# A change to a kernel

A Trainium2 kernel in raw Bass. Each change is traced through the code before it is run; then its result is given, and at the end why.

## The inputs

From the reference program:

~~~python
D_MODEL = 2048
BATCH = 1
SEQ = 256
DEPTH = 1
DEC_BATCH = 8
DEC_SEQ = 1
PAST_LEN = 2048
PAGE_SIZE = 128
D_MIX = D_MODEL
D_HGRN = D_MIX // 2
HGRN_DK = 128
HGRN_DV = 128
HGRN_HEADS = D_HGRN // HGRN_DV
D_FORGET = HGRN_HEADS * HGRN_DK
D_POOL = D_MIX - D_HGRN
POOL_WINDOWS = (2, 4, 8, 16)
N_POOL = len(POOL_WINDOWS)
D_PG = D_POOL // N_POOL
POOL_BUF = max(POOL_WINDOWS) - 1
D_IN = 2 * D_FORGET + 2 * D_HGRN + D_POOL
D_FF = -(-(8 * D_MODEL) // (3 * 256)) * 256
PLE_DIM = 256
CHUNK = 16
EPS = 1e-6
kernel_name = "hymba_hgrn2_multiscale_pool_decoder"
_drawn_inputs = setup_inputs
def setup_inputs(seed: int = 0) -> dict:
    key = jax.random.key(seed)
    ks = jax.random.split(key, 20)
    f32 = jnp.float32
    def nrm(k, shape, scale):
        return jax.random.normal(k, shape, f32) * scale
    def gain(k, shape):
        return 1.0 + 0.02 * jax.random.normal(k, shape, f32)
    return {
        'x_prompt': nrm(ks[0], (BATCH, SEQ, D_MODEL), 1.0),
        'x_sample': nrm(ks[1], (DEC_BATCH, DEC_SEQ, D_MODEL), 1.0),
        'state_hgrn': nrm(ks[2], (DEPTH, DEC_BATCH, HGRN_HEADS, HGRN_DK, HGRN_DV), 0.5),
        'state_pool': nrm(ks[3], (DEPTH, DEC_BATCH, POOL_BUF, D_POOL), 1.0),
        'p_prompt': nrm(ks[4], (DEPTH, BATCH, SEQ, PLE_DIM), 1.0),
        'p_sample': nrm(ks[5], (DEPTH, DEC_BATCH, DEC_SEQ, PLE_DIM), 1.0),
        'g_mix': gain(ks[6], (DEPTH, D_MODEL)),
        'w_in': nrm(ks[7], (DEPTH, D_MODEL, D_IN), D_MODEL ** -0.5),
        'lb_logits': nrm(ks[8], (DEPTH, D_FORGET), 0.5),
        'g_head': gain(ks[9], (DEPTH, HGRN_DV)),
        'w_pool': nrm(ks[10], (DEPTH, N_POOL, D_PG, D_PG), D_PG ** -0.5),
        'pool_scale': gain(ks[11], (DEPTH, D_POOL)),
        'w_out': nrm(ks[12], (DEPTH, D_MIX, D_MODEL), D_MIX ** -0.5),
        'g_ffn': gain(ks[13], (DEPTH, D_MODEL)),
        'w_gate_up': nrm(ks[14], (DEPTH, D_MODEL, 2 * D_FF), D_MODEL ** -0.5),
        'w_down': nrm(ks[15], (DEPTH, D_FF, D_MODEL), D_FF ** -0.5),
        'w_ple': nrm(ks[16], (DEPTH, PLE_DIM, D_MODEL), PLE_DIM ** -0.5),
        'g_ple': gain(ks[17], (DEPTH, D_MODEL)),
        'w_ple_gate': nrm(ks[18], (DEPTH, D_MODEL, D_MODEL), D_MODEL ** -0.5),
        'g_final': gain(ks[19], (D_MODEL,)),
    }
def setup_inputs(seed=0):
    import zlib
    import numpy as np
    out = dict(_drawn_inputs(seed))
    spreads = {}
    factors = {'g_head': 7.106, 'pool_scale': 5.444, 'g_ffn': 4.746, 'g_ple': 7.438, 'g_final': 2.91}
    for name, (base, spread) in spreads.items():
        noise = np.random.default_rng([zlib.crc32(name.encode()), seed]).standard_normal(out[name].shape)
        drawn = base * np.exp(spread * noise) if base else spread * noise
        out[name] = __import__('jax').numpy.asarray(drawn.astype(out[name].dtype))
    for name, factor in factors.items():
        out[name] = (out[name] * factor).astype(out[name].dtype)
    return out
~~~

## The kernel

This version passes the check below. Parts that the changes do not touch are left out, as marked.

~~~python
from contextlib import ExitStack
import numpy as np
import concourse.bass as bass
from concourse import mybir
ALU = mybir.AluOpType
ACT = mybir.ActivationFunctionType
F32 = mybir.dt.float32
F16 = mybir.dt.float16
U8 = mybir.dt.uint8
P = 128
D = 2048
KT = D // P
# ... lines 13 to 15 left out
HEADS = 8
DK = 128
PAIRS = HEADS // 2
QUADS = HEADS // 4
# ... lines 20 to 28 left out
TPG = COLS // P
RAW_SLOTS = 4
HL_SLOTS = 8
# ... lines 32 to 44 left out
for _name, _n in VEC_ROWS:
    VEC_AT[_name] = (sum(n for _, n in VEC_ROWS[:len(VEC_AT)]), _n)
NVEC = sum(n for _, n in VEC_ROWS)
class Stage:
    def __init__(self, prev, groups, bpg, closed=False, vstep=None, after_pad=0, dmas=1,
                 narrow=False, by_block=False, tpg=TPG):
        self.dmas, self.narrow = dmas, narrow
# ... lines 52 to 63 left out
        self.a_end = self.a0 + (0 if by_block else (TPG - 1) * (closings - narrow))
# ... lines 65 to 84 left out
    def one_tile(self, i):
        return self.narrow and isinstance(i, int) and i == self.groups - 1
    def tile_done(self, i, n, j=0):
        if self.one_tile(i):
            return "used", self.block(i, 2 * n + 1) + 1
        if n == TPG - 1:
            return "used", self.block(i, j if self.closed else self.bpg - 1) + 1
        return "acc_done", (j if self.closed else i) * (TPG - 1) + (self.a0 + n + 1)
S_IN = Stage(None, 10, 8)
OUT_GROUPS = D // COLS
S_OUT_O, S_OUT_P = [], []
for _ in range(OUT_GROUPS - 1):
    S_OUT_O.append(Stage(S_OUT_O[-1] if S_OUT_O else S_IN, 1, 4))
S_POOL = Stage(S_OUT_O[-1], 1, 2, closed=True)
S_OUT_O.append(Stage(S_POOL, 1, 4))
for _ in range(OUT_GROUPS):
# ... lines 101 to 105 left out
S_GATE = Stage(S_DOWN, 4, 8, after_pad=1, narrow=True)
# ... lines 107 to 113 left out
IN_BLOCKS = S_IN.b_end
QUAD_AT = (17, 41)
# ... lines 116 to 138 left out
MIX_BLOCKS = [(S_IN, b // 8, b % 8) for b in range(IN_BLOCKS)]
# ... lines 140 to 147 left out
for _b in range(MIX_END):
    if _b == PT_AT:
        JOBS += [(f"pt_{k}", "dve") for k in range(2)]
    for _c in range(QUADS):
        _r = _b - QUAD_AT[_c]
        if _r == 0:
            JOBS += [(f"dg_{_c}_{a}", "dve") for a in range(2)]
        elif _r in range(2, 16, 2):
            JOBS += [(f"lv_{_c}_{_r // 2 - 1}", "dve")]
# ... lines 157 to 166 left out
    for _p in range(PAIRS):
# ... lines 168 to 170 left out
        elif _r in (2, 4):
            JOBS += [(f"ou_{_p}_{_r - 2 + j}", "dve") for j in range(2)]
# ... lines 173 to 176 left out
    if _b in U_LAST_AT:
        JOBS += [(f"ut_{U_LAST_AT.index(_b)}", "act")]
    if _b == OSS_AT:
        JOBS += [("oss", "dve")]
    if _b in O_MIX_AT:
        JOBS += [(f"ot_{O_MIX_AT.index(_b)}", "dve")]
JOBS += [("hs", "dve"), ("hb", "dve"), ("es", "dve")]
Y_GROUPS = (range(0, 4), range(4, 8), range(8, 12))
Y_AT = (1, 3, 5)
# ... lines 186 to 191 left out
SUMS_BEHIND, LAST_TURNS_BEHIND, JOBS_BEHIND = 30, 8, 6
JOB = {name: n for n, (name, _) in enumerate(JOBS)}
# ... lines 194 to 197 left out
def drained_value(n):
    return sum(e == JOBS[n][1] for _, e in JOBS[:n + 1])
def drain_of(name):
    return JOBS[JOB[name]][1], drained_value(JOB[name])
def build(nc, io):
    with ExitStack() as ctx:
# ... lines 204 to 209 left out
        hi, lo = (hl[:, n, :].rearrange("p (s c) -> p s c", s=HL_SLOTS) for n in range(2))
# ... lines 211 to 215 left out
        n_hi = nrm[:, 0:KT * TOK // 2].bitcast(F16).rearrange("p (k t) -> p k t", t=TOK)
        n_lo = nrm[:, KT * TOK // 2:].bitcast(F16).rearrange("p (k t) -> p k t", t=TOK)
# ... lines 218 to 311 left out
        idle16 = hi[:, HL_SLOTS - 1, 0:TOK]
# ... lines 313 to 328 left out
        hi_done, lo_done, used = sem("hi_done"), sem("lo_done"), sem("used")
# ... lines 330 to 338 left out
        const_ready, idle_ready, xq_ready, ns_ready = sem("const_ready"), sem("idle_ready"), sem("xq_ready"), sem("ns_ready")
        xs_ready, ns_hi = sem("xs_ready"), sem("ns_hi")
# ... lines 341 to 361 left out
        named = {"used": used, "acc_done": acc_done}
# ... lines 363 to 369 left out
        def late_bank(n, cols):
            return n if cols is LATE_COLS else n - LATE_TILES[0]
        def wait_tile(eng, st, i, n, j=0):
# ... lines 373 to 381 left out
        def _(sp):
# ... lines 383 to 399 left out
            def one_tile(w):
                return lambda i, j: w[:, 8 * (j % 2):8 * (j % 2) + 8, (i * TPG + j // 2) * P:(i * TPG + j // 2 + 1) * P]
# ... lines 402 to 405 left out
            for i in range(S_IN.groups):
                for j in range(8):
                    load(S_IN, i, j, std(w_in)(IN_COLS[i], j), first=i == 0 and j < RAW_SLOTS)
# ... lines 409 to 432 left out
            for j in range(8):
                load(S_GATE, S_GATE.groups - 1, j, one_tile(w_gate)(S_GATE.groups - 1, j))
# ... lines 435 to 446 left out
            sp.wait_ge(sf_out, 16 * QUADS)
# ... lines 448 to 450 left out
        def _(pool):
# ... lines 452 to 467 left out
            pool.wait_ge(ns_hi, 1)
            nc.gpsimd.tensor_tensor(n_lo[:, :, SEQ:TOK], xs_n, n_hi[:, :, SEQ:TOK], ALU.subtract).then_inc(ns_ready, 1)
# ... lines 470 to 512 left out
            for k in range(1, KT, 2):
                pool.wait_ge(n_hi_ready, KT + k + 1)
                pool.wait_ge(xn_ready, X_SCALED + k + 1)
                nc.gpsimd.tensor_tensor(n_lo[:, k, :], ntmp(k), n_hi[:, k, :], ALU.subtract).then_inc(n_odd, 1)
        @block.scalar
        def _(act):
            def split(st, i, j, half=0):
                act.wait_ge(landed[st.raw_slot(j)], 16 * st.landed(i, j))
                b = st.block(i, j)
                if not (isinstance(b, int) and b < HL_SLOTS):
                    act.wait_ge(used, b - st.hl_before(i, j) + 1)
                nc.scalar.activation(hi[:, st.hl_slot(j, half), :], raw[:, st.raw_slot(j), :], ACT.Copy,
                                     scale=WSCALE).then_inc(hi_done, 1)
            def gates(st, i, ns, c, j=0, reuse=False):
                for n in ns:
# ... lines 528 to 530 left out
                    if st is S_IN and IN_KIND[i] == "f":
# ... lines 532 to 535 left out
                        continue
                    nc.scalar.activation(gate_t[:, n, :], acc[:, n, 0:TOK], ACT.Sigmoid, scale=c).then_inc(gate_ready, 1)
            def group(st, i, evac, nxt=None, between=None, done=AHEAD, late=0):
                for j in range(done, st.bpg):
                    split(st, i, j)
                    if between and j == AHEAD + 1:
                        between()
                if nxt is None:
                    for j in range(AHEAD - late):
                        split(st, i + 1, j)
                else:
                    for j in range(min(AHEAD, nxt.bpg)):
                        split(nxt, 0, j)
                evac()
                for j in range(AHEAD - late, AHEAD):
                    split(st, i + 1, j)
            def wait_job(name):
                act.wait_ge(job_done, job_value(name))
            act.dma_start(ident[:], io["c_ident"]).then_inc(id_in, 16)
            act.dma_start(x_smp, io["x_sample"][:, 0, :]).then_inc(x_in[2], 16)
            act.wait_ge(const_ready, 1)
            nc.scalar.activation(rs[:], ss[:], ACT.Sqrt)
            for a in range(2):
                act.wait_ge(x_in[a], 16)
                if a:
                    act.wait_ge(sq_ready, a)
                nc.scalar.activation(junk[:, 0:HALF_D], x_tok[:, a, 0:HALF_D], ACT.Square, accum_out=sq_act[:, a:a + 1])\
                    .then_inc(sq_ready, 1)
            act.wait_ge(sq_sum, 2)
            nc.scalar.activation(rs10, sq_both, ACT.Sqrt, scale=1.0 / D, bias=eps_t[:]).then_inc(rstd_ready, 1)
            act.wait_ge(job_done, job_value("vec"))
            vec_ps = wrk[:, JOB["vec"] % JOB_BANKS, 0:NVEC]
            nc.scalar.activation(gm8[:], vec_ps[:, 0:KT], ACT.Copy, scale=NSCALE).then_inc(gm_ready, 1)
            nc.scalar.activation(vec[:], vec_ps, ACT.Copy).then_inc(drained["act"], 1)
            split(S_IN, 0, 0)
            act.wait_ge(rs0_ready, 1)
            def x_scaled(c):
                cols = slice(X_CUTS[c], X_CUTS[c + 1])
                nc.scalar.activation(xn_tok[:, 1, cols], x_tok[:, 1, cols], ACT.Copy, scale=rs10[:, 1:2]).then_inc(xn_act, 1)
            act.wait_ge(xs_ready, 1)
            nc.scalar.activation(n_hi[:, :, SEQ:TOK], xs_n, ACT.Copy).then_inc(ns_hi, 1)
# ... lines 577 to 586 stand in the diff
                    nc.scalar.activation(gate_t[:, 3, 0:8], lbt[:, 0, :], ACT.Sigmoid)
                wait_job(f"n1_{k}")
                nc.scalar.activation(n_hi[:, k, 0:SEQ], wrk[:, JOB[f"n1_{k}"] % JOB_BANKS, 0:SEQ], ACT.Copy,
                                     scale=gm8[:, k:k + 1]).then_inc(n_hi_ready, 1)
            def evict_in(i):
                if i in IN_GATED:
                    if i in (3, 6):
                        act.wait_ge(acc_free, TPG * i)
                    gates(S_IN, i, range(TPG), C_N)
                    return
                dst = v_all if IN_KIND[i] == "v" else u_all
                for n in range(TPG):
                    wait_tile(act, S_IN, i, n)
                    if IN_KIND[i] == "v":
                        head, tail, smp = pieces(v_all[:, TPG * IN_HALF[i] + n, :])
                        nc.scalar.activation(head, acc[:, n, 0:P], ACT.Copy, scale=C_N)
                        nc.scalar.activation(backwards(tail), acc[:, n, P:SEQ], ACT.Copy, scale=C_N)
                        nc.scalar.activation(smp, acc[:, n, SEQ:TOK], ACT.Copy, scale=C_N).then_inc(acc_free, 1)
                        continue
                    nc.scalar.activation(dst[:, TPG * IN_HALF[i] + n, :], acc[:, n, 0:TOK], ACT.Copy, scale=C_N)\
                        .then_inc(acc_free, 1)
            def pack_keys(c, l):
                if l == 0:
                    act.wait_ge(acc_free, TPG * (3 * c + 2))
                    if c:
                        wait_job(f"lv_{c - 1}_{LEVELS - 2}")
                        act.wait_ge(drained["act"], drain_of(f"o_{2 * c - 1}")[1])
                else:
                    act.wait_ge(lev_ready, 16 * c + 2 * l + 1)
                    wait_job(f"lv_{c}_{l - 1}")
                k = k_all[:, 4 * c:4 * c + 4, 0:SEQ].rearrange("p h (a n s k) -> p a h n s k", a=2, s=2, k=1 << l)
                to = k_pack.rearrange("p h (n s k) -> p h n s k", s=2, k=1 << l)
                for a in range(2):
                    last = nc.scalar.activation(to[:, :, :, a], k[:, a, :, :, a], ACT.Copy)
                last.then_inc(packed, 1)
            def quad_part(c, r):
                if r in range(0, 14, 2):
# ... lines 624 to 687 left out
            for b in range(MIX_END):
                st, i, j = MIX_BLOCKS[b]
                if st is S_IN and j == 7:
                    evict_in(i)
                if st is S_POOL:
                    pooled(j)
                if st in S_OUT_P and j == 3 and st is not S_OUT_P[-1]:
                    square_h(S_OUT_P.index(st))
                if b + AHEAD > len(EARLY_SPLITS):
                    split(*MIX_BLOCKS[b + AHEAD])
                for c in range(QUADS):
                    quad_part(c, b - QUAD_AT[c])
                for p in range(PAIRS):
                    sample_part(p, b - SAMPLE_AT[p])
                if b in U_LAST_AT:
                    n = U_LAST_AT.index(b)
# ... lines 704 to 717 left out
                if b in O_MIX_AT:
                    mix_high(O_MIX_AT.index(b))
# ... lines 720 to 722 left out
            for j in range(4):
# ... lines 724 to 732 left out
                for k in ((), range(0, 2), range(2, 6), range(6, KT))[j]:
                    if k in FFN_SPLITS:
                        split(S_FFN0, 0, 3 + FFN_SPLITS.index(k))
                    act.wait_ge(xn_ready, X_SCALED + k + 1)
                    nc.scalar.activation(n_hi[:, k, :], ntmp(k), ACT.Copy).then_inc(n_hi_ready, 1)
# ... lines 738 to 746 left out
            def ffn_group(i, nxt, i_nxt):
# ... lines 748 to 751 left out
                act.wait_ge(used, S_FFN.block(i, 3) + 1)
# ... lines 753 to 756 left out
                act.wait_ge(used, S_FFN.block(i, 7) + 1)
# ... lines 758 to 761 left out
            def next_high(i):
                act.wait_ge(h_ready, i + 1)
                at = bass.ds(i * 2, 2)
                nc.scalar.activation(n_hi[:, at, :], h_all[:, at, :], ACT.Copy, scale=HSCALE).then_inc(nh_ready, 1)
            def down_group(i, half, nxt, first=False):
# ... lines 767 to 775 left out
                for j in range(AHEAD):
                    if nxt is S_DOWN:
# ... lines 778 to 780 left out
                if not first:
                    act.wait_ge(used, S_DOWN.block(i, S_DOWN.bpg - 1) + (1 if nxt is S_DOWN else 0))
# ... lines 783 to 829 left out
        def _(dve):
# ... lines 831 to 839 left out
            def split(st, i, j, half=0):
                dve.wait_ge(hi_done, st.block(i, j) + 1)
                stt(lo[:, st.hl_slot(j, half), :], raw[:, st.raw_slot(j), :], WSCALE, hi[:, st.hl_slot(j, half), :],
                    ALU.mult, ALU.subtract).then_inc(lo_done, 1)
            def group(st, i, evac, nxt=None, between=None, done=AHEAD, late=0):
                later = [(st, i, j) for j in range(done, st.bpg)]
                later += [(st, i + 1, j) for j in range(AHEAD - late)] if nxt is None else \
# ... lines 847 to 882 left out
            def half_squares(a):
                dve.wait_ge(x_in[a], 16)
                x = x_tok[:, a, HALF_D:]
                link(nc.vector.tensor_tensor_reduce(junk[:, HALF_D:], x, x, 1.0, 0.0, ALU.mult, ALU.add, sq_dve[:, a:a + 1]))
            half_squares(0)
            wait_job("xs")
            x_s = h_all[:, :, SEQ:TOK]
            link(drain(nc.vector.tensor_copy(x_s, bank("xs")[:, 0:KT * NSAMP].rearrange("p (k b) -> p k b", b=NSAMP)), "xs"))
            link(tt(xs_sq, x_s, x_s, ALU.mult))
            nc.vector.reduce_sum(xs_ssq, xs_sq.rearrange("p k b -> p b k"), axis=mybir.AxisListType.X).then_inc(xq_ready, 1)
            half_squares(1)
            dve.wait_ge(sq_ready, 2)
            tt(sq_both[:, 0:2], sq_act, sq_dve, ALU.add).then_inc(sq_sum, 1)
            wait_job("xq")
            nc.vector.tensor_copy(sq_both[:, 2:], bank("xq")[:, 0:NSAMP]).then_inc(sq_sum, 1)
            dve.wait_ge(sq_sum, 2)
            link(drain(ts(ss10, sq_both, 1.0 / D, EPS, ALU.mult, ALU.add), "xq"))
            dve.wait_ge(rstd_ready, 1)
            nc.vector.reciprocal(rs10, rs10).then_inc(mean_ready, 1)
            dve.wait_ge(mean_ready, 1)
            def v(name):
                at, n = VEC_AT[name]
                return vec[:, at:at + n]
            newton(rs10, ss10, nt10).then_inc(rs0_ready, 1)
            dve.wait_ge(rs0_ready, 1)
            def x_scaled(a, c):
                cols = slice(X_CUTS[c], X_CUTS[c + 1])
                ts(xn_tok[:, a, cols], x_tok[:, a, cols], rs10[:, a:a + 1], None, ALU.mult).then_inc(xn_ready, 1)
            def vectors():
                ts(gf8[:], v("g_ffn"), NSCALE, None, ALU.mult)
                ts(gh8[:], v("g_head"), NSCALE, None, ALU.mult)
                ts(ps8[:], v("pool_scale"), NSCALE * C_N, None, ALU.mult)
                tt(lbt[:, 0, :], v("lb_logits"), v("lb_logits"), ALU.subtract).then_inc(const_ready, 1)
            for a in range(2):
                x_scaled(a, 0)
            split(S_IN, 0, 0)
# ... lines 919 to 930 stand in the diff
                drain(stt(n_lo[:, k, 0:SEQ], bank(f"n1_{k}")[:, 0:SEQ], gm8[:, k:k + 1], n_hi[:, k, 0:SEQ],
                          ALU.mult, ALU.subtract), f"n1_{k}")
            def constants():
                dve.wait_ge(rstd_ready, 2)
                dve.wait_ge(c_in, 32)
                nc.vector.tensor_copy(ident16[:], ident[:])
                nc.vector.tensor_copy(masks[:, 0:P], ident[:])
                for l in range(LEVELS - 2):
                    for a in range(2):
                        at, n = P + 2 * (P - (P >> l)) + a * (64 >> l), 64 >> l
                        last = nc.vector.reduce_sum(masks_f[:, at:at + n],
                                                    ident[:].rearrange("p (n s k) -> p n s k", s=2, k=1 << l)[:, :, a],
                                                    axis=mybir.AxisListType.X)
                link(last)
                nc.vector.tensor_copy(masks[:, P:], masks_f[:, P:]).then_inc(masks_ready, 1)
                link(nc.vector.reciprocal(lbt[:, 2, :], lbt[:, 1, :]))
                link(tt(lbt[:, 2, :], lbt[:, 1, :], lbt[:, 2, :], ALU.mult))
                link(tt(lbt[:, 0, :], lbt[:, 2, :], lbt[:, 2, :], ALU.subtract))
                link(ts(lbt[:, 3, :], lbt[:, 0, :], -1.0, 1.0, ALU.mult, ALU.add))
                link(ts(nomlb[:], lbt[:, 3, :], -1.0, None, ALU.mult))
            def ple_tokens():
                for k in range(2):
                    wait_job(f"pt_{k}")
                    link(ts(pt_hi[:, k, :], bank(f"pt_{k}")[:, 0:TOK], NSCALE, None, ALU.mult))
                    drain(stt(pt_lo[:, k, :], bank(f"pt_{k}")[:, 0:TOK], NSCALE, pt_hi[:, k, :],
                              ALU.mult, ALU.subtract), f"pt_{k}")
            def one(x, i, n=0):
                return x[:, bass.ds(i * TPG + n, 1)]
            def tile_of(x, i, n):
                return one(x, i, n).rearrange("p a t -> p (a t)")
            def evict_in(i):
                if i not in IN_GATED:
                    return
                gate0, at = IN_GATED.index(i) * TPG, TPG * IN_HALF[i]
                for n in range(TPG):
                    dve.wait_ge(gate_ready, gate0 + n + 1)
# ... lines 967 to 980 left out
            def level(c, l):
                hs, size = slice(4 * c, 4 * c + 4), 1 << l
                q, k, f = (halves(x[:, hs, 0:SEQ], l) for x in (q_all, k_all, f_all))
                wait_job(f"lv_{c}_{l}" if l < LEVELS - 1 else f"cr_{c}")
# ... lines 985 to 1000 left out
            def pair_states(p, bs):
                for h in range(2):
                    dve.wait_ge(state_in[h], 16 * (p + 1))
                for bb in bs:
                    name = f"ou_{p}_{bb}"
# ... lines 1006 to 1025 left out
            def take_diagonal(c):
# ... lines 1027 to 1030 left out
                for a in range(2):
                    wait_job(f"dg_{c}_{a}")
                    drain(nc.vector.copy_predicated(scores[:, a], masks[:, 0:P].unsqueeze(1).to_broadcast([P, 4, P]),
                                                    bank(f"dg_{c}_{a}").rearrange("p (h t) -> p h t", h=4)), f"dg_{c}_{a}")
            def take_scores(c, l):
                name = f"lv_{c}_{l}"
                dve.wait_ge(drained["dve"], drain_of(f"lv_{c}_{l - 1}" if l else f"dg_{c}_1")[1])
# ... lines 1038 to 1059 left out
            def quad_rest(c, r):
                if r == 1:
                    take_diagonal(c)
                elif r in range(2, 16, 2):
                    level_total(c, r // 2 - 1)
                elif r in range(3, 17, 2):
                    take_scores(c, (r - 3) // 2)
# ... lines 1067 to 1117 left out
                         m_hi[:, 2 * j:2 * j + 2, 0:SEQ], ALU.subtract), f"ot_{j}")
            def sample_mix(c):
                hs = slice(4 * c, 4 * c + 4)
                link(stt(o_smp[:, hs], o_smp[:, hs], gh8[:, 0:1], sg_all[:, hs, SEQ:TOK], ALU.mult, ALU.mult))
                link(nc.vector.tensor_copy(m_hi[:, hs, SEQ:TOK], o_smp[:, hs]))
                tt(m_lo[:, hs, SEQ:TOK], o_smp[:, hs], m_hi[:, hs, SEQ:TOK], ALU.subtract).then_inc(mix_ready, 1)
            def pooled(j):
                for n in range(TPG):
                    k = TPG * j + n
                    dve.wait_ge(mix_hi, PAIRS + k + 1)
                    stt(m_lo[:, 8 + k, :], acc[:, n, 0:TOK], ps8[:, k:k + 1], m_hi[:, 8 + k, :],
                        ALU.mult, ALU.subtract).then_inc(acc_free, 1)
            def out_tiles(st, i):
                for n in range(TPG):
                    wait_tile(dve, st, 0, n)
                    h = h_all[:, i * TPG + n, :]
                    stt(h, acc[:, n, 0:TOK], C_N, h, ALU.mult, ALU.add).then_inc(acc_free, 1)
            def out_sums(i):
                for n in range(TPG):
                    dve.wait_ge(hsq_ready, i * TPG + (n + 1))
                    dve.wait_ge(out_chain, i * TPG + (TPG + n))
                    tt(h_ssq, h_ssq, gate_t[:, n, :], ALU.add).then_inc(out_chain, 1)
            for b in range(MIX_END):
                st, i, j = MIX_BLOCKS[b]
                if st is S_IN and j == 7:
                    evict_in(i)
                if st in S_OUT_O and j == 3:
                    if st is S_OUT_O[0]:
                        dve.wait_ge(x_ready, KT // 2)
                    out_tiles(st, S_OUT_O.index(st))
                if st is S_POOL:
                    pooled(j)
                    if j == 1:
                        split(*MIX_BLOCKS[b - 1 + AHEAD])
                if st in S_OUT_P and j == 3 and st is not S_OUT_P[-1]:
                    dve.wait_ge(acc_free, st.tile(0, 0))
                    out_tiles(st, S_OUT_P.index(st))
# ... lines 1155 to 1164 stand in the diff
                    constants()
                if b == PT_AT:
                    ple_tokens()
                if b in (24, 48):
                    sample_halves(b // 24 - 1)
                if b == BUF_AT:
                    wait_job("sb")
                    drain(nc.vector.tensor_copy(sb_sum[:].rearrange("p k b -> p (k b)"), bank("sb")[:, 0:64]), "sb")
                if b == U_LAST_AT[1]:
                    sample_windows()
                if b in WINDOW_AT:
                    window(WINDOW_AT.index(b))
                if b == RMS_AT:
                    dve.wait_ge(drained["act"], drain_of(f"o_{PAIRS - 1}")[1])
                    link(ts(ss_o[:], ss_o[:], 1.0 / P, EPS, ALU.mult, ALU.add))
                    nc.vector.reciprocal(rs_o[:], ss_o[:]).then_inc(mean_ready, 1)
                if b == ROOT_AT + 1:
                    dve.wait_ge(rstd_ready, 3)
                    link(newton(rs_o[:], ss_o[:], rt[:].rearrange("p (h a) -> p h a", a=2)))
                if b == SAMPLE_AT[-1] + 10:
                    dve.wait_ge(drained["dve"], drain_of(f"os_{PAIRS - 1}")[1])
                    tt(o_sq[:], o_smp[:], o_smp[:], ALU.mult).then_inc(osq_ready, 1)
                if b == SAMPLE_ROOT_AT + 1:
                    dve.wait_ge(rstd_ready, 4)
                    link(newton(o_sq[:], o_ms[:], gate_t[:, 0, 0:HEADS * NSAMP].rearrange("p (h b) -> p h b", b=NSAMP)))
                    link(tt(o_smp[:], o_smp[:], o_sq[:], ALU.mult))
                if b == PD_LO_AT:
                    dve.wait_ge(pd_hi_ready, 1)
                    stt(pd_lo, pd_all, NSCALE, pd_hi, ALU.mult, ALU.subtract).then_inc(pd_ready, 1)
                if b in O_NORM_AT:
                    h = 2 * O_NORM_AT.index(b)
                    o_normalised(h)
                    o_normalised(h + 1)
                if b in O_MIX_AT:
                    mix_part(O_MIX_AT.index(b))
                if b - 1 in O_MIX_AT:
                    wait_job(f"sf_{QUADS - 1}")
                    mix_low(O_MIX_AT.index(b - 1), O_MIX_AT.index(b - 1) + 1)
# ... lines 1203 to 1227 left out
            for k in range(KT + 2):
                if k < KT:
                    if k == 4:
                        split(S_FFN0, 0, 2)
                    elif k - 2 in FFN_SPLITS:
                        split(S_FFN0, 0, 3 + FFN_SPLITS.index(k - 2))
# ... lines 1234 to 1240 left out
                if k >= 2 and k % 2 == 0:
                    dve.wait_ge(n_hi_ready, KT + k - 1)
                    tt(n_lo[:, k - 2, :], ntmp(k - 2), n_hi[:, k - 2, :], ALU.subtract).then_inc(n_ready, 1)
# ... lines 1244 to 1290 left out
            def token_sums_down(f, cs, n):
                c, m = cs[n], len(cs)
                if f >= 2:
                    base = 4 + (0 if cs is T_SOON else 4 * len(T_SOON))
# ... lines 1295 to 1309 left out
            def up_sums(i, u, f):
                if f == 0:
                    dve.wait_ge(lo_done, S_FFN.block(i, 5 + 2 * u) + 1)
                weight_sums(s_sum[u], S_FFN.hl_slot(4 + 2 * u), f, sum_ready, i * (3 * NPAIRS) + 3 * FAST_PAIRS.index(u))
            def down_sum(i, half, u, f):
                j = DOWN_PAIRS[u]
                if f == 0:
                    dve.wait_ge(lo_done, S_DOWN.block(i, j + 1) + 1)
                    dve.wait_ge(used, S_DOWN.block(i, j - 3 - (S_DOWN.bpg - 8 if u < 2 else 0)) + 1)
# ... lines 1319 to 1343 left out
            def ffn_group(i, nxt, i_nxt, between=None):
# ... lines 1345 to 1363 left out
                if nxt is S_DOWN:
# ... lines 1365 to 1378 left out
            def next_low(i):
                dve.wait_ge(nh_ready, i + 1)
                at = bass.ds(i * 2, 2)
                stt(n_lo[:, at, :], h_all[:, at, :], HSCALE, n_hi[:, at, :], ALU.mult, ALU.subtract).then_inc(n_ready, 2)
# ... lines 1383 to 1385 left out
            def combine_last(s, n):
# ... lines 1387 to 1397 left out
                dve.wait_ge(used, S_DOWN.b_end)
# ... lines 1399 to 1405 left out
            def first_evac():
                h = h_all[:, 0:2, :]
                dve.wait_ge(used, S_DOWN.block(0, S_DOWN.bpg - 1) + 1)
# ... lines 1409 to 1537 left out
            split(S_GATE, last_gate, 6)
            split(S_GATE, last_gate, 7)
            gained(last_gate, (0,))
            y_taken(1)
            gate_tile(last_gate, 1)
            gained(last_gate, (1,))
            y_taken(2)
            dve.wait_ge(gate_chain, (last_gate * TPG + 2) * 3)
            late_tile(2, LATE_COLS, 1, 0, True)
            late_tile(3, LATE_COLS, 2, 4, False)
            dve.wait_ge(tail_chain, 7)
            both = [x[:, SEQ:TOK].unsqueeze(2).to_broadcast([P, NSAMP, KT]) for x in (h_ssq, h_sq)]
            tt(smp_sums.rearrange("p (b k) -> p b k", k=KT), both[0], both[1], ALU.add).then_inc(tail_chain, 1)
            late_gain(2, slice(P, SEQ))
            dve.wait_ge(tail_chain, 6)
            late_gain(3, slice(P, SEQ))
            tt(h_smp.rearrange("p (b k) -> p b k", k=KT), h_all[:, :, SEQ:TOK].rearrange("p k b -> p b k"),
               g_fin.unsqueeze(1).to_broadcast([P, NSAMP, KT]), ALU.mult).then_inc(hg_part, 1)
            late_rstd("ya", 7, 2, slice(1, 3), 1)
            dve.wait_ge(drained["act"], drain_of("yp_2_1")[1])
            scaled(1, slice(0, Y_EARLY))
            scaled(1, slice(Y_EARLY, Y_LATE))
            late_tile(2, LAST_COLS, 3, 8, True)
            late_gain(2, LAST_COLS)
            late_tile(3, LAST_COLS, 4, 12, False)
            late_gain(3, LAST_COLS)
            late_rstd("yb", 8, 1, slice(0, 1), 2)
            dve.wait_ge(drained["dve"], drain_of("yp_2_0")[1])
            scaled(0, slice(0, Y_CUT))
            scaled(0, slice(Y_CUT, Y_LATE))
        @block.tensor
        def _(pe):
            mm = nc.tensor.matmul
            def first_block(small):
                for w, x in ((hi, n_hi), (hi, n_lo), (lo, n_hi)):
                    if w is lo:
                        pe.wait_ge(lo_done, 1)
# ... lines 1575 to 1603 stand in the diff
                            if st is S_IN and IN_KIND[i - 1] == "f":
                                pe.wait_ge(gate_ready, TPG * IN_GATED.index(i - 1) + n + 1)
                            elif sigmoid_frees:
                                pe.wait_ge(gate_ready, t - (S_GATE.t0 - SIG_GATE) - (TPG - 1))
                            elif not (isinstance(t, int) and t < TPG):
                                pe.wait_ge(acc_free, t - (TPG - 1))
                        out = acc[:, n, 0:TOK]
                        for kk in range(8 if narrow else BLOCK_KT):
                            at, kt = layout(j, n, kk) if layout else (kk * COLS + n * P, BLOCK_KT * j + kk)
                            if narrow:
                                at, kt = kk * P, 8 * (j % 2) + kk
                            wh = hi[:, st.hl_slot(j), at:at + P]
                            wl = lo[:, st.hl_slot(j), at:at + P]
                            first = kk == 0 and (j == 0 or st.closed)
                            final = kk == BLOCK_KT - 1 and (j == st.bpg - 1 or st.closed)
                            if narrow:
                                first, final = kk == 0 and j % 2 == 0, kk == 7 and j % 2 == 1
                            mm(out, wh, x_hi[:, kt, :], start=first, stop=False)
                            next(small, None)
                            mm(out, wh, x_lo[:, kt, :], start=False, stop=False)
                            next(small, None)
                            last = mm(out, wl, x_hi[:, kt, :], start=False, stop=final)
                            if narrow:
                                if kk == 7:
                                    last.then_inc(used, 1)
                            elif kk == BLOCK_KT - 1:
                                if n == TPG - 1:
                                    last.then_inc(used, 1)
                                elif final:
                                    last.then_inc(acc_done, 1)
                            next(small, None)
                    for _ in small:
                        pass
            def behind(n, small):
                for _ in range(n):
                    yield
                yield from small
# ... lines 1641 to 1645 left out
            def idle_matmuls(n):
                for _ in range(n):
                    mm(wrk[:, JOB_BANKS - 1, 0:TOK], idle16[:, 0:P], idle16, start=True, stop=True)
            pe.wait_ge(idle_ready, 1)
            idle_matmuls(IDLE_MMS[0])
            pe.wait_ge(id_in, 16)
            pe.wait_ge(x_in[2], 16)
            out = job("xs")
            for k in range(KT):
                last = nc.tensor.transpose(out[:, k * NSAMP:(k + 1) * NSAMP], x_smp[:, k * P:(k + 1) * P],
                                           ident[0:NSAMP, 0:NSAMP])
            last.then_inc(job_done, 1)
            idle_matmuls(IDLE_MMS[1])
            pe.wait_ge(const_ready, 1)
            pe.wait_ge(xq_ready, 1)
            mm(job("xq")[:, 0:NSAMP], ones[:], xs_ssq, start=True, stop=True).then_inc(job_done, 1)
            idle_matmuls(IDLE_MMS[2])
            pe.wait_ge(v_in, 16 * len(VEC_ROWS))
            nc.tensor.transpose(job("vec")[:, 0:NVEC], vec_rows, ident[0:NVEC, 0:NVEC]).then_inc(job_done, 1)
            idle_matmuls(IDLE_MMS[3])
            pe.wait_ge(mean_ready, 1)
            idle_matmuls(IDLE_MMS[4])
            pe.wait_ge(rs0_ready, 1)
            idle_matmuls(IDLE_MMS[5])
            def n_features(k):
                out = job(f"n1_{k}")
                if k * P in X_CUTS:
                    c = X_CUTS.index(k * P)
                    pe.wait_ge(xn_ready, 2 + c)
                    if c:
                        pe.wait_ge(xn_act, c)
                nc.tensor.transpose(out[:, 0:P], xn_tok[:, 0, k * P:(k + 1) * P], ident[:])
                yield
                nc.tensor.transpose(out[:, P:SEQ], xn_tok[:, 1, k * P:(k + 1) * P], ident[:]).then_inc(job_done, 1)
                yield
            for k in range(2):
                for _ in n_features(k):
# ... lines 1683 to 1693 stand in the diff
            def ple_features():
                pe.wait_ge(p_in, 32)
                outs = [job(f"pt_{k}") for k in range(2)]
                for k, out in enumerate(outs):
                    for a in range(2):
                        nc.tensor.transpose(out[:, a * P:(a + 1) * P], ple_tok[:, a, k * P:(k + 1) * P], ident[:])
                        yield
                for k, out in enumerate(outs):
                    nc.tensor.transpose(out[:, SEQ:TOK], ple_smp[:, k * P:(k + 1) * P], ident[0:NSAMP, 0:NSAMP])\
                        .then_inc(job_done, 1)
                yield
            def sample_kv(p):
                pe.wait_ge(kv4_ready, p // 2 + 1)
                out = job(f"kv_{p}").bitcast(F16)
                for n in range(8):
                    at = 16 * (p % 2) + 4 * (n % 4)
                    last = nc.tensor.transpose(out[:, n * P:(n + 1) * P],
                                               kv_wide[p // 2][:, n // 4, at:at + 4, :].rearrange("p c r -> p (c r)"),
                                               ident16[:])
                    if n == 7:
                        last.then_inc(job_done, 1)
                    yield
            def prompt_v(p):
                out = job(f"vt_{p}")
                for n in range(4):
                    last = nc.tensor.transpose(out[:, n * P:(n + 1) * P],
                                               v_all[:, 2 * p + n // 2, (n % 2) * P:(n % 2 + 1) * P], ident[:])
                    if n == 3:
                        last.then_inc(job_done, 1)
                    yield
            def outer(p, bs):
                if bs[0] == 0:
                    pe.wait_ge(drained["act"], drain_of(f"kv_{p}")[1])
                for bb in bs:
                    out = job(f"ou_{p}_{bb}")
                    rows = slice(32 * bb, 32 * bb + 4)
# ... lines 1730 to 1733 left out
            def diagonal(c):
                pe.wait_ge(acc_free, TPG * (3 * c + 2))
                for a in range(2):
                    out = job(f"dg_{c}_{a}")
# ... lines 1738 to 1744 left out
            def level_scores(c, l):
                out = job(f"lv_{c}_{l}")
# ... lines 1747 to 1775 left out
            def pair_out(p):
                c = p // 2
                out = job(f"o_{p}")
                pe.wait_ge(drained["dve"], drain_of(f"lv_{c}_{LEVELS - 2}")[1])
# ... lines 1780 to 1866 left out
            def in_jobs(b):
                if b == PT_AT:
                    yield from ple_features()
                for c in range(QUADS):
                    yield from quad_jobs(c, b - QUAD_AT[c])
# ... lines 1872 to 1875 left out
                if b in U_LAST_AT:
                    yield from last_u(U_LAST_AT.index(b))
                if b == OSS_AT:
                    yield from sample_sums()
                if b in O_MIX_AT:
                    yield from o_features(O_MIX_AT.index(b))
            for i in range(1, S_IN.groups):
                stream(S_IN, i, n_hi, n_lo, woven=lambda j: behind(JOBS_BEHIND, in_jobs(8 * i + j)))
# ... lines 1884 to 1889 left out
            for i, st in enumerate(S_OUT_O):
# ... lines 1891 to 1894 left out
                stream(st, 0, m_hi, m_lo, ready=out_ready if i == 0 else None,
                       woven=lambda j: behind(JOBS_BEHIND, in_jobs(IN_BLOCKS + 4 * i + j)))
# ... lines 1897 to 1914 left out
            stream(S_PLE, 0, pt_hi, pt_lo, ready=sum_h, layout=lambda j, n, kk: (kk * COLS + n * P, kk))
# ... lines 1916 to 1918 left out
            stream(S_FFN0, 0, n_hi, n_lo, ready=ffn_ready)
            def corrections(b, slot, s, q, x_hi, x_lo, kt, t, begin, end, done, n):
# ... lines 1921 to 1928 left out
                for out, left, right, ready in ((b.p2, w(0, 1), r(1, 0), 0), (b.p4, w(1, 1), rs_(3), 0),
# ... lines 1930 to 1932 left out
                    if ready:
                        pe.wait_ge(done, n + ready)
                    for a in range(2):
                        mm(out, left(0, a), right(1, a), start=begin and a == 0 and out is b.p1, stop=False,
# ... lines 1937 to 1939 left out
            def ffn_block(i, j):
# ... lines 1941 to 1943 left out
                for m in range(2):
# ... lines 1945 to 1949 left out
                    for kk in range(4):
                        at, kt = kk * 256 + m * P, 4 * jj + kk
                        wh, wl = hi[:, slot, at:at + P], lo[:, slot, at:at + P]
                        mm(out, wh, n_hi[:, kt, :], start=jj == 0 and kk == 0, stop=False, skip_group_check=bool(up))
                        if not fast:
                            mm(out, wh, n_lo[:, kt, :], start=False, stop=False, skip_group_check=bool(up))
                            last = mm(out, wl, n_hi[:, kt, :], start=False, stop=jj == 3 and kk == 3,
                                      skip_group_check=bool(up))
                if fast:
# ... lines 1959 to 1961 left out
                    last = corrections(banks[1], slot, s_sum[u], 2 * (j % 2), n_hi, n_lo, 4 * jj, lambda h, f, a: t16[:, h, f, 2 * jj + a, :],
                                       j == 4 + 2 * FAST_PAIRS[0], jj == 3,
                                       sum_ready, i * (3 * NPAIRS) + 3 * FAST_PAIRS.index(u))
                last.then_inc(used, 1)
# ... lines 1966 to 1974 left out
            def down_block(i, half, j, plain, final=False):
# ... lines 1976 to 1983 left out
                for m in range(2):
                    out = (b.a, b.b)[m][:, 0:TOK]
                    for kk in range(4):
                        at, kt = kk * 256 + m * P, 4 * j + kk
                        wh, wl = hi[:, slot, at:at + P], lo[:, slot, at:at + P]
# ... lines 1989 to 2002 left out
                last.then_inc(used, 1)
# ... lines 2004 to 2013 left out
            def y_transposes(c):
                ks = Y_GROUPS[c]
                pe.wait_ge(hg_ready, ks[-1] + 1)
                for a in range(2):
                    out = job(f"yp_{c}_{a}")
# ... lines 2019 to 2023 left out
            stream(S_GATE, 0, n_hi, n_lo, ready=lambda j: pe.wait_ge(n_ready, KT // 2 + 2 * j + 2))
            with pe.Fori(1, S_GATE.groups - 1) as i:
                stream(S_GATE, i, n_hi, n_lo, sigmoid_frees=True)
            last_gate = S_GATE.groups - 1
            stream(S_GATE, last_gate, n_hi, n_lo, sigmoid_frees=True, blocks=2 * LATE_TILES[0],
                   woven=lambda j: y_transposes(Y_AT.index(j)) if j in Y_AT else iter(()))
            def late_pass(n, cols, small):
                out = acc[:, late_bank(n, cols), cols]
                pe.wait_ge(gate_ready, SIG_GATE + last_gate * TPG + (n + 1 - TPG if cols is LATE_COLS else n - 1))
                for j in (2 * n, 2 * n + 1):
                    pe.wait_ge(lo_done, S_GATE.block(last_gate, j) + 1)
                    for kk in range(8):
                        kt, slot = 8 * (j % 2) + kk, S_GATE.hl_slot(j)
                        wh, wl = hi[:, slot, kk * P:(kk + 1) * P], lo[:, slot, kk * P:(kk + 1) * P]
                        begin = j == 2 * n and kk == 0
                        end = j == 2 * n + 1 and kk == 7
                        mm(out, wh, n_hi[:, kt, cols], start=begin, stop=False)
                        next(small, None)
                        mm(out, wh, n_lo[:, kt, cols], start=False, stop=False)
                        next(small, None)
                        last = mm(out, wl, n_hi[:, kt, cols], start=False, stop=end)
                        if not end:
                            next(small, None)
                last.then_inc(tail_acc, 1)
                for _ in small:
                    pass
            def late_sums():
                out = job("ya")
                pe.wait_ge(tail_chain, 8)
                for src in (h_ssq, h_sq):
                    mm(out[:, 0:1], src[:, P:SEQ], ones[:, 0:1], start=src is h_ssq, stop=src is h_sq)
# ... lines 2055 to 2068 left out
            late_pass(3, LATE_COLS, iter(()))
# ... lines 2070 to 2082 left out
            for _ in last_turns((14,)):
                pass
# ... lines 2085 to 2087 left out
            for _ in last_turns((15,)):
                pass
# ... lines 2090 to 2111 left out
def kernel(**inputs):
# ... lines 2113 to 2124 left out
    return tuple(r.results[0][f"out_{name}_dram"] for name, _ in _OUTS)
~~~

## The check

Each version is built for the chip and then run in the instruction-level simulator with its race detector on. The run must end, and the outputs must be finite and agree with the reference within bounds. A version can fail by a data race, a semaphore race, a deadlock, NaN or inf, wrong values, a read of memory that it has not written, or a refusal by the build. The simulator fills memory that was never written with NaN and refuses most reads of bytes that still belong to an earlier tile.

## Change 1, to the kernel above

~~~diff
--- before.py
+++ after.py
@@ -577,10 +577,12 @@
             for k in range(KT):
                 if k == 2:
                     x_scaled(1)
+                if k == 4:
+                    x_scaled(2)
                 if k in EARLY_SPLITS:
                     split(S_IN, 0, EARLY_SPLITS.index(k) + 1)
-                if k in (3, 4, 6):
-                    x_scaled((3, 4, 6).index(k) + 2)
+                if k in (7, 9):
+                    x_scaled((7, 9).index(k) + 3)
                 if k == EXP_K:
                     act.wait_ge(const_ready, 2)
                     nc.scalar.activation(lbt[:, 1, :], lbt[:, 0, :], ACT.Exp).then_inc(rstd_ready, 1)
@@ -919,12 +921,10 @@
             x_scaled(0, 1)
             dve.wait_ge(drained["act"], drain_of("vec")[1])
             for k in range(KT):
-                if k == 2:
-                    x_scaled(0, 2)
+                if k in (4, 7, 9):
+                    x_scaled(0, (4, 7, 9).index(k) + 2)
                 if k in EARLY_SPLITS:
                     split(S_IN, 0, EARLY_SPLITS.index(k) + 1)
-                if k in (3, 5):
-                    x_scaled(0, k // 2 + 2)
                 if k == VEC_K:
                     vectors()
                 dve.wait_ge(n_hi_ready, k + 1)
@@ -1155,10 +1155,14 @@
                     out_sums(S_OUT_P.index(st))
                 for c in range(QUADS):
                     quad_update(c, b - QUAD_AT[c])
+                for c in range(QUADS):
+                    if (b - QUAD_AT[c]) % 2:
+                        quad_rest(c, b - QUAD_AT[c])
                 if b + AHEAD > len(EARLY_SPLITS) and b != POOL_AT:
                     split(*MIX_BLOCKS[b + AHEAD])
                 for c in range(QUADS):
-                    quad_rest(c, b - QUAD_AT[c])
+                    if (b - QUAD_AT[c]) % 2 == 0:
+                        quad_rest(c, b - QUAD_AT[c])
                 for p in range(PAIRS):
                     sample_rest(p, b - SAMPLE_AT[p])
                 if b == CONST_AT:
@@ -1575,29 +1579,28 @@
                     for kk in range(BLOCK_KT):
                         if x is n_lo:
                             pe.wait_ge(drained["dve"], drain_of(f"n1_{kk}")[1])
+                            pe.wait_ge(ns_ready, 1)
                         elif w is hi:
                             pe.wait_ge(n_hi_ready, kk + 1)
                         for n in range(TPG):
                             cols = slice(kk * COLS + n * P, kk * COLS + (n + 1) * P)
                             last = mm(acc[:, n, 0:TOK], w[:, 0, cols], x[:, kk, :], start=kk == 0 and x is n_hi and w is hi,
                                       stop=False)
-                    if w is hi:
-                        for _ in range(TPG * (x is n_lo)):
-                            next(small, None)
-                    else:
-                        last.then_inc(used, 1)
-                for _ in small:
-                    pass
+                    if x is n_hi and w is hi:
+                        for _ in small:
+                            pass
             def stream(st, i, x_hi, x_lo, ready=None, layout=None, sigmoid_frees=False, woven=None, blocks=None):
                 for j in range(blocks or st.bpg):
+                    small = woven(j) if woven else iter(())
+                    narrow = st.one_tile(i)
+                    if st is S_IN and j == 0 and i == 0:
+                        pe.wait_ge(hi_done, 1)
+                        ready(j)
+                        first_block(small)
+                        continue
                     pe.wait_ge(lo_done, st.block(i, j) + 1)
                     if ready:
                         ready(j)
-                    small = woven(j) if woven else iter(())
-                    narrow = st.one_tile(i)
-                    if st is S_IN and j == 0 and i == 0:
-                        first_block(small)
-                        continue
                     for n in (j // 2,) if narrow else range(TPG):
                         if j == 0 or st.closed or (narrow and j % 2 == 0):
                             t = st.tile(i, n, j)
@@ -1683,11 +1686,11 @@
                     pass
             def first_ready(j):
                 if j == 0:
-                    pe.wait_ge(ns_ready, 1)
+                    pe.wait_ge(ns_hi, 1)
                 else:
                     pe.wait_ge(drained["dve"], drain_of(f"n1_{2 * j + 1}")[1])
             def first_jobs(j):
-                for k in (2, 3, 4, 5) if j == 0 else (2 * j + 4, 2 * j + 5):
+                for k in ((2, 3), (4, 5, 6, 7))[j] if j < 2 else (2 * j + 4, 2 * j + 5):
                     if k < KT:
                         yield from n_features(k)
             stream(S_IN, 0, n_hi, n_lo, ready=first_ready, woven=first_jobs)
~~~

### Trace

1. The diff, hunk by hunk.
 - Hunk 1 (ACT loop over `k`): `x_scaled(2)` moves from k=3 to k=4, `x_scaled(3)` from 4 to 7 and `x_scaled(4)` from 6 to 9. It touches `xn_tok[:, 1]` and `xn_act`.
 - Hunk 2 (DVE loop): `x_scaled(0, 2..4)` moves from k=2, 3, 5 to k=4, 7, 9. It touches `xn_tok[:, 0]` and `xn_ready`.
 - Hunk 3 (DVE mix loop): `quad_rest` with odd `b - QUAD_AT[c]` goes ahead of the `split`; even ones stay behind it.
 - Hunk 4 (PE `first_block`): adds `ns_ready` in the `n_lo` pass, moves the woven jobs behind the first pass, and removes the lines `else: last.then_inc(used, 1)`.
 - Hunk 4, continued (PE `stream`): block 0 of `S_IN` skips the leading `lo_done` wait and takes `hi_done` ≥ 1.
 - Hunk 5: `first_ready(0)` takes `ns_hi` instead of `ns_ready`; `first_jobs` yields k=2,3 at j=0, then 4 to 7 at j=1.

2. Hunks 1 and 2: is a transpose able to want a chunk that the engines have not yet reached? `n_features(k)` waits `xn_ready` ≥ 2+c and `xn_act` ≥ c where `k * P in X_CUTS`. The values of `X_CUTS` are on a left-out line. The new places k=4, 7, 9 would be safe for cuts at tiles no lower than those, since ACT issues `x_scaled` before `wait_job(f"n1_{k}")` of the same k. The order of chunks is still 1, 2, 3, 4 on both engines, so the counts keep their meaning. Whether the cuts fit cannot be settled from the printed lines.

3. Hunk 3: does the move alter the order of DVE drains or read scores too early? `QUAD_AT = (17, 41)`, a distance of 24, so both quads have the same parity at any b, and r of 1 to 16 never overlaps between them. Odd r runs `take_diagonal`, which waits on `wait_job`, or `take_scores`, which waits on `drained["dve"]`. The `split` between them writes `lo` and increments `lo_done` only, so drain order is unchanged. The new risk is a DVE wait ahead of a split. At r=3, b=20, `take_scores` reads the job `lv_0_0`, which is listed in `JOBS` at r=2, which is PE block 19, one block before. The split passed over is of block 20+AHEAD, so PE at block 19 does not need it. That closes by these lines.

4. Hunk 4, reads of block 0. Pass 1 (`hi`, `n_hi`): `pe.wait_ge(hi_done, 1)` covers the `hi` slot 0 write by ACT. `n_hi_ready` ≥ kk+1 covers the prompt columns, and `first_ready(0)` now waits `ns_hi` ≥ 1, incremented by the ACT write of `n_hi[:, :, SEQ:TOK]`. Pass 2 reads `n_lo`: the drain of `n1_{kk}` covers the DVE columns and the new `ns_ready` wait covers the GPSIMD write of sample columns. Pass 3 reads `lo` after `lo_done` ≥ 1. Each read has its writer's wait.

5. Hunk 5: can the jobs starve block 0 or block 1? BLOCK_KT is 16 tiles over 8 blocks, 2. Pass 1 needs n1_0 and n1_1, both transposed before the stream. Block 1 waits the drain of n1_3; k=2 and 3 are emitted inside block 0 after pass 1. Block 2 waits n1_5; 4 to 7 are emitted in block 1. Block 3 waits n1_7, also emitted. Block 4 waits n1_9; 8 and 9 are emitted at j=2. Block 7 waits n1_15; 14 and 15 are emitted at j=5. Every tile is produced before its wait.

6. The removed increment: who now increments `used` for block 0? In the old text the `else` branch was taken once, for `w is lo`, after the kk loop. In the new text the only statements after the kk loop are `if x is n_hi and w is hi:` and the drain of `small`. The matmul in `first_block` carries no `then_inc`, and `stream` does `first_block(small)` then `continue`, which passes over the `last.then_inc(used, 1)` at n == TPG-1. So block 0 raises `used` by 0, and blocks 1 to 7 of group 0 raise it to 7.

7. Does a wait need the eighth count? `COLS` follows from 10 groups over D_IN = 5120: 512 columns, so TPG = 4. `tile_done(0, 3)` returns `"used", self.block(i, self.bpg - 1) + 1`, that is block 7 plus 1 = 8. ACT at b=7 runs `evict_in(0)`; in the printed ungated branch `wait_tile(act, S_IN, 0, 3)` is called for n=3, ahead of its increment of `acc_free`. In the gated branch, `gates` has its lines before the Sigmoid left out; its Sigmoid reads the same `acc[:, 3]`, which has to follow the last block.

8. Could `used` reach 8 from block 8? Block 8 is group 1, j=0. Its increment sits on the last matmul of tile n=3. Before tile 3, with t=7, PE runs either `pe.wait_ge(gate_ready, TPG * IN_GATED.index(0) + 4)` for kind "f", or `pe.wait_ge(acc_free, 7 - 3)`, which is 4. Both counts come from the eviction of tile 3 of group 0, which waits `used` ≥ 8. So PE waits for the eviction, the eviction waits for block 8, and block 8 sits behind PE's wait. Tiles 0 to 2 are released through `acc_done` (block 7 increments it with `final`), so `acc_free` gets to 3 only.

9. Does the missing count cause an earlier fault? The split of block 8 waits `used` ≥ b − hl_before + 1; with 8 slots that is 1, now met after block 1 rather than block 0. That is a later release, so slot 0 is not overwritten while read. Block 1 itself needs only slots already free, so the run goes on to the end of group 0.

10. Weighing. The reads of block 0 and the job order close; the `X_CUTS` places stay unseen. The lost increment leaves `used` at 7 while tile 3 of group 0 needs 8, and the cycle PE, ACT (or the gating pair), PE holds on every schedule. Waiting counts only come late, so no unordered access precedes it. The forecast is that the run stops in group 1, block 0, with PE and the evicting engine waiting on each other for ever.

Verdict before the run: it deadlocks (chance of passing: 3 in 100).

### Result

The version deadlocked.

~~~text
DeadlockException: Deadlock detected!
simulate(): machine quiescent with 46 timeline(s) still parked — deadlock:
  core 0 I-2417: parked on SemWait { wait: SyncWait { sync_type: semaphore, id: 109, ant_name: Some("gate_ready"), wait_mode: sem_ge_imm, wait_value: Some(4), wait_reg: None }, receive_overhead_ns: 7 }
  core 0 I-5140: parked on SemWait { wait: SyncWait { sync_type: semaphore, id: 108, ant_name: Some("acc_free"), wait_mode: sem_ge_imm, wait_value: Some(4), wait_reg: None }, receive_overhead_ns: 29 }
[cut]
~~~

## Trying a fix

Steps 6 to 8 found this: hunk 4 removed `last.then_inc(used, 1)` from `first_block`. The waits printed, `gate_ready` ≥ 4 and `acc_free` ≥ 4, fit the fourth tile of group 0, whose eviction needs `used` at 8. The message is cut and names no engine, so their owners stay likely.

~~~diff
--- before.py
+++ after.py
@@ -1587,4 +1587,6 @@
                             last = mm(acc[:, n, 0:TOK], w[:, 0, cols], x[:, kk, :], start=kk == 0 and x is n_hi and w is hi,
                                       stop=False)
+                    if w is lo:
+                        last.then_inc(used, 1)
                     if x is n_hi and w is hi:
                         for _ in small:
~~~

The last matmul of the `lo` pass raises `used` once more, after all three passes over slot 0. Group 0 then reaches 8 before PE enters block 8, so tile 3 can be evicted, and the split into slot 0 is released only after its last read. The jobs stay behind the first pass. The risk left is in what the stop hid: the moved `quad_rest` calls run only from block 18 on, beside left-out lines. The patch adds no wait, so it can close no cycle. Chance of passing: 88 in 100.

The patched version passed the check.

The run confirms that the restored count frees group 0; the patched version was not run on a chip. The patch cures the fault and gives up no part of the change, though no hunk was tested alone. The forecast's "run only from block 18 on" is false: the loop calls `quad_rest` at every even b, and of the printed branches the first odd one to act is r = 1, at b = 18.

## Why change 1 failed

The rule is `tile_done`: for n = TPG - 1 it returns `"used", self.block(i, ...) + 1`, so every block that a later wait on `used` counts has to raise `used` once, block 0 included. Before the change the `else` branch, taken for `lo`, gave block 0 its count, since `continue` skips the increments in `stream`. A chip would hang too: the Trainium skill's page "Debugging Trainium Hangs" names an unsatisfiable set of semaphore waits as a cause.

The trace in hindsight. The forecast was right. Steps 6 to 8 decided it. Step 8 gave two forms of PE's wait, both for 4. PE can stand at one of them only, and the second parked wait is then likely one that the trace did not name, such as DVE's wait on `gate_ready` in `evict_in`; the kinds of the groups are left out.

Step 9 was inferred with the lines of `hl_before` and `hl_slot` left out, but nothing in the results speaks against it. Step 7 rested on left-out lines of `gates`. Step 2's doubt about `X_CUTS` is settled for the simulator by the patched version, which keeps those hunks and passes.

To carry over. When a special-case block is rewritten and leaves the common path by `continue`, recount each semaphore that the common path or the removed lines incremented, against the absolute values later waits expect.
